# A change to a kernel

A Trainium2 kernel in raw Bass. Each change is traced through the code before it is run; then its result is given, and at the end why.

## The inputs

From the reference program:

~~~python
D_MODEL = 1024
BATCH = 1
SEQ = 256
DEPTH = 2
GRID_W = 64
CTX_LEN = 256
NORM_EPS = 1e-6
N_MOD = 6
HEAD_DIM = 64
N_Q_HEADS = 8
N_KV_HEADS = 2
GROUP = N_Q_HEADS // N_KV_HEADS
ATTN_W = N_Q_HEADS * HEAD_DIM
KV_W = N_KV_HEADS * HEAD_DIM
Q_BLOCK = 128
ROPE_THETA = 10000.0
HYENA_W = D_MODEL // 4
HYENA_SHORT = 3
HYENA_BANDS = 16
HYENA_EMB = 1 + 2 * HYENA_BANDS
HYENA_FFN = 64
HYENA_FAST_DECAY = 0.3
HYENA_SLOW_DECAY = 1.5
HYENA_TARGET = 1e-2
CONF_W = D_MODEL // 4
CONF_K = 31
N_BRANCH = 3
K_OFF = ATTN_W
HY_OFF = K_OFF + 2 * KV_W
CF_OFF = HY_OFF + 3 * HYENA_W
G_OFF = CF_OFF + 2 * CONF_W
IN_W = G_OFF + N_BRANCH * D_MODEL
N_EXPERTS = 16
N_GROUPS = 4
TOPK_GROUPS = 1
TOP_K = 2
EXPERT_FF = D_MODEL // 2
kernel_name = "hybrid_gated_attn_hyena_conformer_moe"
F32 = jnp.float32
~~~

The reference program's inputs, by name, type and shape:

~~~text
x: float32 [1, 256, 1024]
c: float32 [1, 1024]
ctx: float32 [1, 256, 1024]
c_ctx: float32 [1024]
w_mod: float32 [2, 1024, 6144]
b_mod: float32 [2, 6144]
g_norm1: float32 [2, 1024]
g_norm2: float32 [2, 1024]
w_in: float32 [2, 1024, 5120]
q_norm: float32 [2, 64]
k_norm: float32 [2, 64]
hy_short_w: float32 [2, 3, 768]
hy_short_b: float32 [2, 768]
hy_w1: float32 [2, 33, 64]
hy_b1: float32 [2, 64]
hy_w2: float32 [2, 64, 64]
hy_b2: float32 [2, 64]
hy_w3: float32 [2, 64, 512]
hy_freq: float32 [2, 64]
hy_bias: float32 [2, 256]
cf_dw_w: float32 [2, 31, 256]
cf_dw_b: float32 [2, 256]
cf_ln_g: float32 [2, 256]
cf_ln_b: float32 [2, 256]
p_attn: float32 [2, 512, 1024]
p_hyena: float32 [2, 256, 1024]
p_conv: float32 [2, 256, 1024]
w_out: float32 [2, 1024, 1024]
w_router: float32 [1024, 16]
b_router: float32 [16]
w_exp_gate: float32 [2, 16, 1024, 512]
w_exp_up: float32 [2, 16, 1024, 512]
w_exp_down: float32 [2, 16, 512, 1024]
~~~

## The kernel

This version passes the check below. Parts that the changes do not touch are left out, as marked.

~~~python
import math
from contextlib import ExitStack
import numpy as np
import concourse.bass as bass
from concourse import mybir
TABLES, TABLE_COLS = {}, 0
for _name, _n in (("ident", 128), ("ones", 128), ("headmean", 128), ("before", 128), ("iota", 128), ("rot", 128),
                  ("headsum", 2), ("fold", 2), ("first", 36), ("cosT", 256), ("sinT", 256)):
    TABLES[_name] = (TABLE_COLS, _n)
    TABLE_COLS += -(-_n // 8) * 8
def shape_constants(seq, hyena_w):
    f = np.float32
# ... lines 13 to 15 left out
    row, col = (t // 64)[:, None] * inv, (t % 64)[:, None] * inv
# ... lines 17 to 29 left out
    feat = np.concatenate([tl, np.cos(fr * w), -np.sin(fr * w)], axis=-1)
    lo, hi = math.log(1e-2) / 1.5, math.log(1e-2) / 0.3
    deltas = np.tile(np.linspace(lo, hi, hyena_w), 2)
    decay = np.exp(-tl * np.abs(deltas))
    tile2 = lambda a: np.ascontiguousarray(a.reshape(2, 128, -1).transpose(1, 0, 2)).reshape(128, -1)
# ... lines 35 to 46 left out
    for name, (c, n) in TABLES.items():
        packed[:, c:c + n] = tables[name]
    return {
# ... lines 50 to 56 stand in the diff
    L, D = a["w_mod"].shape[0], a["w_mod"].shape[1]
    def blocks(w, n):
        k, cols = w.shape[1] // P, w.shape[2]
        return w.reshape(L, k, P, cols // n, n).transpose(0, 3, 2, 1, 4).reshape(L, cols // n, P, k * n)
    def rows(w):
        return w.reshape(L, -1, P)
    def short(w):
        return np.concatenate([w, np.zeros_like(w)], axis=1)[:, None, :]
# ... lines 65 to 83 left out
def hybrid_backbone(nc, A, out):
    f32, f32r, i32 = mybir.dt.float32, mybir.dt.float32r, mybir.dt.int32
    ALU, ACT, AX = mybir.AluOpType, mybir.ActivationFunctionType, mybir.AxisListType
    MUL, ADD, SUB = ALU.mult, ALU.add, ALU.subtract
    P = 128
    KT, TOK = A["xT"].shape[1], A["xT"].shape[2]
    SEQ, D = TOK // 2, KT * P
    DEPTH, NE, FF = A["expert"].shape[0], A["expert"].shape[1], D // 2
# ... lines 92 to 94 left out
    RING = 3
    BIG = 1.0e30
    NI = NE + (2 * TOK - 1) // P
    TWO_PI_HI, TWO_PI_LO, ROUND = 6.28125, 2 * math.pi - 6.28125, 1.5 * 2.0 ** 23
    PI = 3.1415925
    LAYER_SEMS = (
        "hn", "mean_sq", "root",
        "H_ok", "U", "Y", "aT", "a_hi", "a_lo", "act_a", "affin", "cf_mean", "cf_n", "cf_o",
# ... lines 103 to 115 stand in the diff
    for j in range(8):
        units += [("in", j), ("mod", 16 + j)]
    FIRST_GATE = len(units)
# ... lines 119 to 123 left out
    at = {u: n for n, u in enumerate(units)}
    n_tiles = {"mod": 1, "in": 2, "gate": 2, "proj_h": 8, "proj_a": 4, "proj_c": 8, "out": 2}
    first_tile, total = [], 0
    for kind, _ in units:
# ... lines 128 to 130 left out
        kind, j = units[n]
        if kind in ("in", "gate"):
# ... lines 133 to 143 left out
    with ctx:
        base = [-(-nc.sbuf_base // 64) * 64]
        LIMIT = nc.sbuf_usable_end
        def at_byte(name, shape, dt, off):
            size = 4 * int(np.prod(shape[1:]))
            assert off + size <= LIMIT, (name, off + size - LIMIT)
            return nc.alloc_sbuf_tensor_at(name, shape, dt, offset=off)
# ... lines 151 to 163 left out
        ident, ones, headmean, before, iota, rot, headsum, fold, first, cosT, sinT = (
# ... lines 165 to 175 left out
        CONV = region(4)
        conv = at_byte("conv", [P, 2, TOK], f32, CONV)
        R1, R2, R3, R4 = region(16), region(16), region(16), region(16)
        R5, R6, R7, R8 = region(8), region(8), region(8), region(8)
        R9, RK, RV = region(12), region(4), region(2)
        K = 1024
        xT = at_byte("xT", [P, KT, TOK], f32, R7)
        h_hi, h_lo = at_byte("h_hi", [P, KT, TOK], f32r, R1), at_byte("h_lo", [P, KT, TOK], f32r, R2)
# ... lines 184 to 193 left out
        feat = at_byte("feat", [33, SEQ], f32, CONV)
# ... lines 195 to 200 left out
        decay = at_byte("decay", [P, 2, 512], f32, R4)
# ... lines 202 to 223 left out
        oh_hi, oh_lo = at_byte("oh_hi", [P, 2, TOK], f32r, R7), at_byte("oh_lo", [P, 2, TOK], f32r, R7 + 4 * K)
        gsig = at_byte("gsig", [P, 2, TOK], f32, R3 + 12 * K)
        probs = at_byte("probs", [P, 3, 512], f32, R9)
        pT = at_byte("pT", [P, 3, 512], f32, R9 + 6 * K)
        oa_hi, oa_lo = at_byte("oa_hi", [P, 4, TOK], f32r, R5), at_byte("oa_lo", [P, 4, TOK], f32r, R6)
        csq = at_byte("csq", [P, 2, TOK], f32, R9)
# ... lines 230 to 253 stand in the diff
        yrow = at_byte("yrow", [P, D], f32, R6 + 4 * K)
        HU, EW, EP = UE // 2, 12, 6
        stage_b = at_byte("stage_b", [P, 4 * HU], f32, R3)
# ... lines 257 to 264 left out
        mask_sums = at_byte("mask_sums", [P, 5 * NE], f32, R9 + 11 * K)
        lgT = at_byte("lgT", [NE, TOK], f32, R9 + 9 * K)
        comb = at_byte("comb", [P, 2, D], f32, R3 + 8 * K)
# ... lines 268 to 273 stand in the diff
        numbers = sorted(x.num for x in sems.values())
        assert numbers == list(range(numbers[0], numbers[0] + len(numbers)))
        def sem(l, name):
            if name in LAYER_SEMS:
                return sems[name]
            if (l, name) not in sems:
                sems[l, name] = ctx.enter_context(nc.semaphore(f"{name}_{l}"))
            return sems[l, name]
        class Program:
            def __init__(self, eng, name):
                self.eng, self.steps, self.count = eng, sem("all", name), 0
            def step(self, ins):
                self.count += 1
                ins.then_inc(self.steps, 1)
            def sync(self):
                self.eng.wait_ge(self.steps, self.count)
            def then(self, ins):
                self.step(ins)
                self.sync()
# ... lines 293 to 297 left out
        def filter_loads(eng, l):
            def load(l, name, dst, src):
                eng.dma_start(dst, src).then_inc(sem(l, name), 16)
# ... lines 301 to 306 left out
        def _(sp):
            def load(l, name, dst, src):
                sp.dma_start(dst, src).then_inc(sem(l, name), 16)
            for l in range(DEPTH):
                def unit(l, n):
                    if n >= RING:
                        sp.wait_ge(sem(l, "hi"), n - RING + 1)
                        sp.wait_ge(sem(l, "lo"), n - RING + 1)
                    sp.dma_start(stage[n % RING][:, :], unit_source(l, n)).then_inc(sem("all", f"w{n % RING}"), 16)
                T = span(l)
                S = lambda name, l=l: sem(l, name)
                if l > 0:
                    sp.wait_ge(sem("all", "layer_done"), l)
                    sp.sem_inc(sem("all", "passed"), 1)
                    filter_loads(sp, l)
                for n in range(NU):
                    if l == 0 or n >= RING:
                        unit(l, n)
                    if n == RING - 1:
                        load(l, "fil2_in", decay[:, :, :], A["c_decay"])
# ... lines 327 to 336 stand in the diff
                        load(l, "tab_in", fwd[:, :, :, :], A["c_fwd"])
                        load(l, "tab_in", inv[:, :, :, :], A["c_inv"])
                sp.wait_ge(sem(l, "lo"), NU)
                def expert_unit(e, i, j):
                    sp.wait_ge(S("e_lo"), i * EW + j + 1)
                    if j == 8:
                        sp.sem_inc(sem("all", "passed"), 1)
                    src = A["expert"][l, bass.ds(e, 1), j, :, :].rearrange("a p n -> p (a n)")
                    sp.dma_start(estage(j), src).then_inc(S(f"ew{j}"), 16)
# ... lines 346 to 354 stand in the diff
                for j in range(6):
                    expert_unit(0, 0, j)
# ... lines 357 to 369 stand in the diff
                    for n in range(RING):
                        unit(l + 1, n)
                sp.sem_inc(sem("all", "engine_done"), 1)
                sp.wait_ge(sem("all", "layer_done"), l + 1)
            sp.wait_ge(sem("all", "rows_out"), 2 * 16)
        @block.gpsimd
        def _(pool):
            def load(l, name, dst, src):
                pool.dma_start(dst, src).then_inc(sem(l, name), 16)
            for l in range(DEPTH):
                T = span(l)
                S = lambda name, l=l: sem(l, name)
                if l > 0:
                    pool.wait_ge(sem("all", "layer_done"), l)
                    pool.sem_inc(sem("all", "passed"), 1)
                HALF = KT * TOK // 2
                pool.wait_ge(S("zr"), first_tile[at["gate", 0]])
                pool.wait_ge(S("spill"), 16)
                load(l, "x_back", xT[:, 0:KT // 2, :], x_spill[:, 0:HALF])
                for t in range(KT):
                    pool.wait_ge(S("m_hi"), t + 1)
                    nc.gpsimd.tensor_tensor(m_lo[:, t, 0:T], merged[:, t, 0:T], m_hi[:, t, 0:T].bitcast(f32), SUB).then_inc(S("m_lo"), 1)
                pool.wait_ge(S("zr"), first_tile[at["out", 0]])
# ... lines 393 to 399 stand in the diff
                        pool.indirect_dma_start(
                            out=yg[:, t, c, :], out_offset=None, in_=y_rows,
                            in_offset=bass.IndirectOffsetOnAxis(ap=rowid[:, 2 * t + c:2 * t + c + 1], axis=0),
                        ).then_inc(S(f"yg{t // 2}"), 16)
                pool.sem_inc(sem("all", "engine_done"), 1)
        @block.scalar
        def _(act):
            a = Program(act, "act_steps")
            def fn(out_, in_, f, **kw):
                return nc.scalar.activation(out_, in_, f, **kw)
            def load(l, name, dst, src):
                act.dma_start(dst, src).then_inc(sem(l, name), 16)
            for l in range(DEPTH):
# ... lines 413 to 417 left out
                def split(n):
                    act.wait_ge(sem("all", f"w{n % RING}"), 16 * (l * len(range(n % RING, NU, RING)) + n // RING + 1))
                    if n >= RING:
                        act.wait_ge(S("zr"), first_tile[n - RING + 1])
                    fn(whi[n % RING][:, :], stage[n % RING][:, :], ACT.Copy).then_inc(S("hi"), 1)
# ... lines 423 to 426 left out
                if l > 0:
                    act.wait_ge(sem("all", "layer_done"), l)
                    act.sem_inc(sem("all", "passed"), 1)
# ... lines 430 to 436 left out
                    act.wait_ge(sem("all", "c_in"), 32)
                    fn(ccol_s[:, :], ccol[:, :], ACT.Silu).then_inc(sem("all", "c_silu"), 1)
                    act.wait_ge(sem("all", "c_silu"), 1)
                    act.wait_ge(sem("all", "cst_zero"), 1)
                    fn(cst[:, :, 0:2], ccol_s[:, :].rearrange("p (s k) -> p k s", s=2), ACT.Copy).then_inc(sem("all", "c_hi"), 1)
# ... lines 442 to 450 left out
                for n, (kind, j) in enumerate(units):
# ... lines 452 to 468 left out
                                act.wait_ge(sem("all", "x_in"), 16)
# ... lines 470 to 556 left out
                    if 1 <= i <= NH and NS == 2:
                        act.wait_ge(S("pT"), NF * i)
                        fn(pT[:, 2, :], bank[5][:, :], ACT.Copy).then_inc(S("pT_act"), 1)
                    if 0 <= i < NH:
                        act.wait_ge(S("nmax"), i + 1)
                        if i >= 1:
                            act.wait_ge(S("pT"), NF * i)
# ... lines 564 to 569 left out
                    if 1 <= i <= NH:
                        if i % 2 == 0:
                            act.wait_ge(S("pv"), i)
                            fn(oa_hi[:, i // 2 - 1, 0:T], bank[7][:, 0:T], ACT.Copy).then_inc(S("oa_hi"), 1)
# ... lines 574 to 580 left out
                    if n == at["gate", 10]:
                        for t in range(2):
# ... lines 583 to 586 left out
                            fn(oc_hi[:, t, 0:T], co[:, t, 0:T], ACT.Copy).then_inc(S("oc_hi"), 1)
                    if kind == "proj_c":
                        for t in range(KT):
                            act.wait_ge(S("mg_c"), t + 1)
                            fn(m_hi[:, t, 0:T], merged[:, t, 0:T], ACT.Copy).then_inc(S("m_hi"), 1)
                squares(KT - 2, KT)
                act.wait_ge(S("mean_sq"), 5)
                fn(rs[:, 0:T], rs[:, 0:T], ACT.Sqrt).then_inc(S("root"), 1)
                act.wait_ge(S("zr"), total)
# ... lines 596 to 620 stand in the diff
                    fn(half_unit(whi, j % EP), estage(j), ACT.Copy).then_inc(S("e_hi"), 1)
                def gathered(i):
                    act.wait_ge(S("e_used"), i * EW - 4 + EP)
# ... lines 624 to 632 stand in the diff
                    for c in range(2):
                        ins = fn(yrow[:, c * 512:(c + 1) * 512], bank[6 + c][:, :], ACT.Copy)
                    ins.then_inc(S("e_yev"), 1)
                def item(i, more):
# ... lines 637 to 640 left out
                    fn(act_s[:, :], bank[0][:, :], ACT.Silu).then_inc(S("silu"), 1)
                    esplit(i, 10)
                    esplit(i, 11)
                    if more:
                        esplit(i + 1, 0)
                        gathered(i + 1)
# ... lines 647 to 662 stand in the diff
                y_evac(last + 1)
                act.sem_inc(sem("all", "engine_done"), 1)
                if l == DEPTH - 1:
                    for t in range(2):
                        act.wait_ge(S("x_moe"), (t + 1) * KT)
                        act.dma_start(out[:, :, t * P:(t + 1) * P], xT[:, :, t * P:(t + 1) * P]).then_inc(sem("all", "rows_out"), 16)
                    act.wait_ge(sem("all", "rows_out"), 32)
        @block.vector
        def _(dve):
            v = Program(dve, "dve_steps")
            V = nc.vector
            def tt(o, x, y, op):
                return V.tensor_tensor(o, x, y, op)
            def ts(o, x, s1, s2, op0, op1=None):
                return V.tensor_scalar(o, x, s1, s2, op0, op1) if op1 is not None else V.tensor_scalar(o, x, s1, None, op0)
# ... lines 678 to 684 stand in the diff
                T = span(l)
                NS = seqs(l)
# ... lines 687 to 690 left out
                def split(n):
                    dve.wait_ge(S("hi"), n + 1)
                    if n >= RING:
                        dve.wait_ge(S("zr"), first_tile[n - RING + 1])
                    tt(wlo[n % RING][:, :], stage[n % RING][:, :], whi[n % RING][:, :].bitcast(f32), SUB).then_inc(S("lo"), 1)
# ... lines 696 to 714 left out
                def inverse_rms(name, T_, bnk):
                    dve.wait_ge(S(f"{name}_stat"), KT)
                    ts(rs[:, 0:T_], bnk[:, 0:T_], 1.0 / D, EPS, MUL, ADD).then_inc(S("mean_sq"), 1)
# ... lines 718 to 720 left out
                    dve.wait_ge(sem("all", "layer_done"), l)
                    dve.sem_inc(sem("all", "passed"), 1)
                dve.sem_inc(S("glu_free"), 1)
                if l == 0:
                    dve.wait_ge(sem("all", "c_hi"), 1)
                    tt(cst[:, :, 2:4], ccol_s[:, :].rearrange("p (s k) -> p k s", s=2), cst[:, :, 0:2].bitcast(f32), SUB).then_inc(sem("all", "c_lo"), 1)
# ... lines 727 to 750 left out
                for n, (kind, j) in enumerate(units):
# ... lines 752 to 779 left out
                    if n == at["mod", 19]:
                        dve.wait_ge(S("f_mm"), 6)
                        v.step(V.tensor_copy(H[:, 0, :, :].rearrange("p f n -> p (f n)"), bank[3][:, :]))
                        V.tensor_copy(H[:, 1, :, :].rearrange("p f n -> p (f n)"), bank[4][:, :]).then_inc(S("H_ok"), 1)
                    if 1 <= n - H_SLOT <= KT:
                        k = n - H_SLOT
                        dve.wait_ge(S("h_hi"), k)
                        tt(h_lo[:, k - 1, :], hm[:, (k - 1) % 2, :], h_hi[:, k - 1, :].bitcast(f32), SUB).then_inc(S("h_lo"), 1)
                    if kind == "in" and j < 2:
                        for t in range(2):
                            i = 2 * j + t
                            dve.wait_ge(S(f"zf{(m + t) % 2}"), (m + t) // 2 + 1)
                            if i == 0:
                                dve.wait_ge(S("h_lo"), KT)
                            ts(q[:, i, 0:T], zraw[:, i, 0:T], vcol(94), None, MUL).then_inc(S("q_g"), 1)
                    if n == Q_SLOT:
                        dve.wait_ge(S("q_stat"), 1)
                        NQ = NT * NH
                        fl = rsq[:, :, :].rearrange("p t h -> p (t h)")
                        ts(fl[:, 0:NQ], bank[5][:, 0:NQ], 1.0, 64.0 * EPS, MUL, ADD).then_inc(S("mean_sq"), 1)
                    if n == Q_SLOT + 1:
                        dve.wait_ge(S("root"), 2)
                        v.then(V.reciprocal(fl[:, 0:NQ], fl[:, 0:NQ]))
                        for i in range(4):
                            dve.wait_ge(S("q_rot"), 4)
                            dve.wait_ge(S("q_g"), i + 1)
                            v.then(tt(ropet[:, i % 2, :], bank[2 + i // 2][:, (i % 2) * SEQ:(i % 2 + 1) * SEQ], sinT[:, :], MUL))
                            v.then(tt(q[:, i, 0:SEQ], q[:, i, 0:SEQ], cosT[:, :], MUL))
                            tt(q[:, i, 0:SEQ], q[:, i, 0:SEQ], ropet[:, i % 2, :], ADD).then_inc(S("q_ok"), 1)
                    if n == K_SLOT:
                        dve.wait_ge(S("k_stat"), 1)
                        ts(krs[:, :], bank[4][:, :], EPS, None, ADD).then_inc(S("mean_sq"), 1)
                    if n == K_SLOT + 1:
# ... lines 813 to 815 left out
                        ts(kraw[:, :], kraw[:, :], vcol(95), None, MUL).then_inc(S("k_g"), 1)
                    if n == KROT_SLOT + 1:
                        dve.wait_ge(S("k_rot"), 1)
# ... lines 819 to 826 stand in the diff
                                if (g, h) != (1, 1):
                                    v.step(ins)
                        ins.then_inc(S("k_ok"), 1)
                    if kind == "in" and 3 <= j < 6:
                        for t in range(2):
# ... lines 832 to 837 left out
                            stt(dst[:, :, 0:SEQ - 1], src[:, :, 1:SEQ], vcol(64 + 12 + i), dst[:, :, 0:SEQ - 1], MUL, ADD).then_inc(S("short"), 1)
                        if j == 5:
                            for t in range(2):
                                dve.wait_ge(S("short"), 5 + t)
                                tt(zhy[:, 2 + t, 0:T], zhy[:, 4 + t, 0:T], zhy[:, 2 + t, 0:T], MUL).then_inc(S("u"), 1)
                    if n == U_SLOT:
                        dve.wait_ge(S("uT"), 2)
                        V.tensor_copy(urow[:, 1, 0:T], bank[6][:, 0:T]).then_inc(S("u_dve"), 1)
# ... lines 846 to 896 left out
                        V.tensor_copy(pT[:, 1, :], bank[6][:, :]).then_inc(S("pT_dve"), 1)
# ... lines 898 to 910 left out
                    if 1 <= i <= NH and i % 2 == 0:
                        dve.wait_ge(S("oa_hi"), i // 2)
                        tt(oa_lo[:, i // 2 - 1, 0:T], bank[7][:, 0:T], oa_hi[:, i // 2 - 1, 0:T].bitcast(f32), SUB).then_inc(S("oa_lo"), 1)
                    if at["in", 7] <= n < at["gate", 8] and n + 1 != at["proj_h", 0] and taps_done < 31:
                        more = 2 if n < FIRST_GATE else 4
                        taps(taps_done, taps_done + more)
                        taps_done = min(31, taps_done + more)
                        if taps_done == 31:
                            dve.sem_inc(S("conv_ok"), 1)
                    if n == at["gate", 8]:
                        dve.wait_ge(S("cf_mean"), 1)
                        for t in range(2):
                            stt(conv[:, t, 0:T], bank[5][:, 0:T], -1.0 / 256, conv[:, t, 0:T], MUL, ADD).then_inc(S("cf_xc"), 1)
                    if n == at["gate", 9]:
                        dve.wait_ge(S("cf_var"), 1)
                        ts(crs[:, 0:T], bank[6][:, 0:T], 1.0 / 256, EPS, MUL, ADD).then_inc(S("mean_sq"), 1)
# ... lines 927 to 930 left out
                    if n == at["gate", 10]:
                        for t in range(2):
                            dve.wait_ge(S("oc_hi"), t + 1)
                            tt(oc_lo[:, t, 0:T], co[:, t, 0:T], oc_hi[:, t, 0:T].bitcast(f32), SUB).then_inc(S("oc_lo"), 1)
# ... lines 935 to 946 left out
                dve.sem_inc(S("e_lo"), EW)
                def esplit(i, j):
# ... lines 949 to 965 stand in the diff
                aff = rt[:, 0, 0:W]
                e3 = lambda x: x.rearrange("p (t e) -> p t e", e=NE)
                row = lambda i: rt[:, i, 0:W]
# ... lines 969 to 1007 left out
                ins.then_inc(S("routed"), 1)
                for c in range(2):
                    v.then(tt(row(6), aff, row(3 + c), MUL))
                    v.then(V.reduce_sum(tokv[:, 1 + c, 0:NT], e3(row(6)), AX.X))
                v.then(tt(tokv[:, 3, 0:NT], tokv[:, 1, 0:NT], tokv[:, 2, 0:NT], ADD))
# ... lines 1013 to 1020 stand in the diff
                for c in range(2, TOK // P):
                    v.then(stt(chunks[:, :], counts, float(c * P), chunks[:, :], ALU.is_gt, ADD))
                v.then(V.memset(ends[:, :, :], 0.0))
# ... lines 1024 to 1031 left out
                v.then(V.reduce_sum(item_f[:, :], before_end[:, :, :], AX.X))
                v.then(V.tensor_copy(items_i[0:1, 0:NI], item_f[0:1, :]))
                ts(items_i[0:1, NI:NI + 1], end[0:1, NE - 1:NE], -1.0, None, ADD).then_inc(S("items_ok"), 1)
# ... lines 1035 to 1069 stand in the diff
                    dve.wait_ge(S("e_used"), i * EW + 8 + EP)
                    tt(act_a[:, :], act_s[:, :], bank[1][:, :], MUL).then_inc(S("act_a"), 1)
                    if more:
                        esplit(i + 1, 0)
                    dve.wait_ge(S("a_hi"), i + 1)
                    tt(a_lo[:, :, :].rearrange("p k n -> p (k n)"), bank[0][:, :], a_hi[:, :, :].rearrange("p k n -> p (k n)").bitcast(f32), SUB).then_inc(S("a_lo"), 1)
# ... lines 1076 to 1097 stand in the diff
                dve.wait_ge(S("y_out"), (last + 3) * 16)
                dve.sem_inc(S("rows_ok"), 1)
                for t in range(NT + 1):
                    if t < NT:
# ... lines 1102 to 1105 left out
                        stt(comb[:, t % 2, :], yg[:, t, 1, :], tokv[:, 2, t:t + 1], comb[:, t % 2, :], MUL, ADD).then_inc(S("combined"), 1)
                    if t >= 1:
                        u = t - 1
                        dve.wait_ge(S("combT"), u + 1)
                        for k in range(KT):
                            b = 2 * (u % 2) + k // 4
                            c_ = slice(u * P, (u + 1) * P)
                            stt(xT[:, k, c_], bank[b][:, (k % 4) * P:(k % 4 + 1) * P], shift(5, k, u // 2), xT[:, k, c_], MUL, ADD).then_inc(S("x_moe"), 1)
                dve.wait_ge(S("x_moe"), NT * KT)
                dve.sem_inc(S("moe_x"), 1)
                if l < DEPTH - 1:
                    dve.wait_ge(sem("all", "engine_done"), 4 * (l + 1))
                    dve.sem_clear(range(numbers[0], numbers[-1] + 1)).then_inc(sem("all", "layer_done"), 1)
                else:
                    dve.sem_inc(sem("all", "layer_done"), 1)
        @block.tensor
        def _(pe):
            MM = nc.tensor.matmul
            def T_(o, i, n=P):
                return nc.tensor.transpose(o, i, ident[0:n, 0:n])
            pe.wait_ge(sem("all", "const_in"), 2 * 16)
            for l in range(DEPTH):
# ... lines 1128 to 1134 left out
                    pe.wait_ge(sem("all", "layer_done"), l)
                    pe.sem_inc(sem("all", "passed"), 1)
# ... lines 1137 to 1145 left out
                def mod_columns(jj):
# ... lines 1147 to 1150 left out
                    for c in range(2):
                        col = (2 * jj + c) * 2
# ... lines 1153 to 1159 left out
                for n, (kind, j) in enumerate(units):
                    m = first_tile[n]
                    unit_ready(n)
                    hi, lo = unit_view(whi[n % RING], n), unit_view(wlo[n % RING], n)
# ... lines 1164 to 1166 left out
                            pe.wait_ge(sem("all", "c_lo"), 1)
# ... lines 1168 to 1304 left out
                    if 0 <= i < NH:
# ... lines 1306 to 1318 left out
                        ins.then_inc(S("score"), 1)
                    if 1 <= i <= NH:
                        if NS == 2:
                            pe.wait_ge(S("pT_act"), NS * (i - 1) + 1)
# ... lines 1323 to 1325 left out
                            ins.then_inc(S("pT"), 1)
# ... lines 1327 to 1334 left out
                        pe.wait_ge(S("pT_act"), NS * (i - 1) + 1)
                        pe.wait_ge(S("pT_dve"), i)
                        for kt in range(4):
                            ins = MM(o[:, 0:SEQ], vv(kt), pT[:, kt // 2, (kt % 2) * 256:(kt % 2 + 1) * 256], start=(kt == 0), stop=(kt == 3))
                        if NS == 2:
                            pe.wait_ge(S("pT_act"), NS * i)
                            for kt in range(2):
                                ins = MM(o[:, SEQ:TOK], vv(2 + kt), pT[:, 2, kt * 256:(kt + 1) * 256], start=(kt == 0), stop=(kt == 1))
                        ins.then_inc(S("pv"), 1)
# ... lines 1344 to 1348 left out
                    if n == at["gate", 9]:
                        pe.wait_ge(S("cf_sq"), 2)
                        for t in range(2):
                            ins = MM(bank[6][:, 0:T], ones[:, :], csq[:, t, 0:T], start=(t == 0), stop=(t == 1))
# ... lines 1353 to 1359 stand in the diff
                    ins = MM(bank[7][0:NE, 0:T], wr[:, k, :], h2T[:, k, 0:T], start=(k == 0), stop=(k == KT - 1))
                    if k < 4:
                        for t in range(NT):
                            row = T_(row_bank(t)[:, k * P:(k + 1) * P], h2T[:, k, t * P:(t + 1) * P])
                            if k == 3:
                                row.then_inc(S("rows"), 1)
# ... lines 1366 to 1372 stand in the diff
                    if t == 0:
                        pe.wait_ge(S("lgT"), 1)
                        for tt_ in range(NT):
                            ins = T_(bank[7][:, tt_ * NE:(tt_ + 1) * NE], lgT[:, tt_ * P:(tt_ + 1) * P], NE)
                        ins.then_inc(S("logits"), 1)
                pe.wait_ge(S("routed"), 1)
                MM(bank[7][:, 0:NT * NE], before[:, :], rt[:, 5, 0:NT * NE], start=True, stop=False)
# ... lines 1380 to 1403 stand in the diff
                    for j in range(8):
                        pe.wait_ge(S("e_lo"), i * EW + j + 1 + EW)
                        hi = half_unit(whi, j % EP).rearrange("p (k n) -> p k n", k=2)
                        lo = half_unit(wlo, j % EP).rearrange("p (k n) -> p k n", k=2)
                        for k in range(2):
                            kk = 2 * (j % 4) + k
                            o = bank[j // 4][:, :]
                            MM(o, xg_hi[:, kk, :], hi[:, k, :], start=(kk == 0), stop=False)
                            MM(o, xg_hi[:, kk, :], lo[:, k, :], start=False, stop=False)
                            ins = MM(o, xg_lo[:, kk, :], hi[:, k, :], start=False, stop=(kk == KT - 1))
# ... lines 1414 to 1430 stand in the diff
                    for j in range(8, EW):
                        pe.wait_ge(S("e_lo"), i * EW + j + 1 + EW)
                        hi, lo = half_unit(whi, j % EP), half_unit(wlo, j % EP)
                        kk = j - 8
                        for c in range(2):
                            o = bank[6 + c][:, :]
                            cc = slice(c * 512, (c + 1) * 512)
                            MM(o, a_hi[:, kk, :], hi[:, cc], start=(kk == 0), stop=False)
# ... lines 1439 to 1448 stand in the diff
                for t in range(NT):
                    pe.wait_ge(S("combined"), t + 1)
                    if t >= 2:
                        pe.wait_ge(S("x_moe"), (t - 1) * KT)
# ... lines 1453 to 1456 left out
                pe.sem_inc(sem("all", "engine_done"), 1)
# ... lines 1458 to 1480 left out
~~~

## The check

Each version is built for the chip and then run in the instruction-level simulator with its race detector on. The run must end, and the outputs must be finite and agree with the reference within bounds. A version can fail by a data race, a semaphore race, a deadlock, NaN or inf, wrong values, a read of memory that it has not written, or a refusal by the build. The simulator fills memory that was never written with NaN and refuses most reads of bytes that still belong to an earlier tile.

## Change 1, to the kernel above

~~~diff
--- before.py
+++ after.py
@@ -50,7 +50,7 @@
         "c_tables": packed,
         "c_fwd": np.concatenate([tile2(cc), tile2(ss)], axis=1),
         "c_inv": np.concatenate([tile2(cc.T / seq), tile2(ss.T / seq)], axis=1),
-        "c_feat": feat.T, "c_decay": tile2(decay),
+        "c_feat": feat.T, "c_decay": tile2(decay), "c_zero": np.zeros((128, 4 * hyena_w)),
     }, f
 def weight_layouts(a):
     P = 128
@@ -103,13 +103,13 @@
         "cf_sq", "cf_var", "cf_xc", "combT", "lg", "lgT", "combined", "conv_ok", "e_hi", "e_lo",
         "e_used", "e_yev", "ew0", "ew1", "ew2", "ew3", "ew4", "ew5", "ew6", "ew7", "ew8", "ew9", "ew10", "ew11",
         "exp", "f_abs", "f_arg", "f_mm", "f_raw", "f_sd", "f_sin",
-        "g_cols", "g_rows", "glu_free", "glu_ok", "h2", "h_hi", "h_lo", "hi",
+        "g_cols", "glu_free", "glu_ok", "h2", "h_hi", "h_lo", "hi",
         "hm", "hy_o", "k_g", "k_ok", "k_rot", "k_sq", "k_stat", "lo", "logits", "m_hi",
         "m_lo", "mg_a", "mg_c", "mg_h", "mod_done", "modcol", "moe_x", "n1_sq", "n1_stat", "n2_sq", "n2_stat", "nmax", "oa_hi", "oa_lo", "oc_hi", "oc_lo",
-        "oh_hi", "oh_lo", "pT", "pT_act", "pT_dve", "pick", "places", "probs", "pv", "q_g", "q_ok", "q_rot", "q_sq", "q_stat", "items_ok", "routed",
-        "row_hi", "row_lo", "rows", "rows_ok", "score", "short", "silu", "tab_in", "u", "uT",
+        "oh_hi", "oh_lo", "pT", "pT_act", "pT_dve", "places", "probs", "pv", "q_g", "q_ok", "q_rot", "q_sq", "q_stat", "items_ok", "routed",
+        "row_a", "row_d", "rows", "rows_ok", "rowid_ok", "scattered", "xload", "score", "short", "silu", "tab_in", "u", "uT",
         "u_act", "u_dve", "v_ok", "vrows",
-        "x_moe", "xg_hi", "xg_lo", "xr_a", "xr_d", "y_hy", "y_out", "zf0", "zf1",
+        "x_moe", "xg_hi", "xg_lo", "y_hy", "y_out", "zf0", "zf1",
         "zr", "fil_in", "fil2_in", "spill",
     )
     units = [("mod", j) for j in range(16)]
@@ -230,24 +230,20 @@
         crs = at_byte("crs", [P, TOK], f32, R9 + 4 * K)
         co = at_byte("co", [P, 2, TOK], f32, R9 + 6 * K)
         oc_hi, oc_lo = at_byte("oc_hi", [P, 2, TOK], f32r, R8), at_byte("oc_lo", [P, 2, TOK], f32r, R8 + 4 * K)
-        t_hi, t_lo = at_byte("t_hi", [P, 4, D], f32r, R1), at_byte("t_lo", [P, 4, D], f32r, R2)
+        trow = at_byte("trow", [P, 4, D], f32, R1)
         h2T = at_byte("h2T", [P, KT, TOK], f32, R3)
         wr = at_byte("wr", [P, KT, NE], f32, R9)
         rt = at_byte("rt", [P, 14, 64], f32, R9 + 512)
         grp = at_byte("grp", [P, 8, 16], f32, R9 + 512 + 3584)
-        posm = at_byte("posm", [P, 4, NI + 1], f32, R9 + 5 * K)
         tokv = at_byte("tokv", [P, 6, 4], f32, R9 + 5 * K + 512)
         rowid = at_byte("rowid", [P, 8], i32, R9 + 6 * K)
         chunks, starts = at_byte("chunks", [P, NE], f32, R9 + 6 * K + 64), at_byte("starts", [P, NE], f32, R9 + 6 * K + 128)
         ends = at_byte("ends", [P, 2, 8 + NE], f32, R9 + 6 * K + 192)
-        item_base = at_byte("item_base", [P, NI + 1], f32, R9 + 6 * K + 384)
         item_f = at_byte("item_f", [P, NI], f32, R9 + 6 * K + 512)
         items_i = at_byte("items_i", [1, NI + 1], i32, R9 + 6 * K + 640)
         before_end = at_byte("before_end", [P, NI, NE], f32, R9 + 7 * K)
         xpick = at_byte("xpick", [P, D], f32, RK)
-        zero_rows = at_byte("zero_rows", [P, D], f32, RK)
         xg_hi, xg_lo = at_byte("xg_hi", [P, KT, P], f32r, R4), at_byte("xg_lo", [P, KT, P], f32r, R4 + 4 * K)
-        pick = at_byte("pick", [P, 4, P], f32r, R4 + 8 * K)
         act_s = at_byte("act_s", [P, FF], f32, R4 + 10 * K)
         act_a = at_byte("act_a", [P, FF], f32, R4 + 12 * K)
         a_hi, a_lo = at_byte("a_hi", [P, 4, P], f32r, R5), at_byte("a_lo", [P, 4, P], f32r, R5 + 2 * K)
@@ -268,6 +264,7 @@
         bank = [ctx.enter_context(nc.psum_tensor(f"bank{i}", [P, 512], f32)) for i in range(8)]
         x_spill = nc.dram_tensor("x_spill", (P, KT * TOK), f32, kind="Internal").ap()
         y_rows = nc.dram_tensor("y_rows", ((NI + 1) * P, D), f32, kind="Internal").ap()
+        x_rows = nc.dram_tensor("x_rows", ((NI + 1) * P, D), f32, kind="Internal").ap()
         def row_bank(b):
             return bank[b % 7]
         sems = {name: ctx.enter_context(nc.semaphore(name)) for name in LAYER_SEMS}
@@ -327,10 +324,11 @@
                         load(l, "fil2_in", fwd0[:, :, :, :], A["c_fwd"])
                     if n == 6:
                         load(l, "spill", x_spill, xT[:, :, :].rearrange("p k n -> p (k n)"))
-                    if l == 0 and n == at["in", 1]:
-                        sp.wait_ge(sem("all", "zeros"), 1)
-                        for b in range(NE + 1, NI + 1):
-                            load("all", "y_zeroed", y_rows[b * P:(b + 1) * P, :], zero_rows[:, :])
+                    if l == 0 and at["in", 1] <= n < at["in", 1] + NI:
+                        b = n - at["in", 1] + 1
+                        load("all", "rows_zeroed", x_rows[b * P:(b + 1) * P, :], A["c_zero"])
+                        if b > NE:
+                            load("all", "rows_zeroed", y_rows[b * P:(b + 1) * P, :], A["c_zero"])
                     if n == at["in", 3]:
                         sp.wait_ge(sem(l, "spill"), 16)
                         sp.wait_ge(sem(l, "h_lo"), KT)
@@ -346,9 +344,17 @@
                 def y_out(i):
                     sp.wait_ge(S("e_yev"), i + 1)
                     sp.dma_start(y_rows[bass.ds(i * P, P), :], yrow[:, :]).then_inc(S("y_out"), 16)
-                def second_half(e, i):
+                def load_rows(i):
+                    if isinstance(i, int) and i == 0:
+                        sp.wait_ge(S("scattered"), 2 * (T // P) * 16)
+                    else:
+                        sp.wait_ge(S("g_cols"), i * 2)
+                    sp.dma_start(xpick[:, :], x_rows[bass.ds((i + 1) * P, P), :]).then_inc(S("xload"), 16)
+                def second_half(e, i, more):
                     for j in range(6, 10):
                         expert_unit(e, i, j)
+                    if more:
+                        load_rows(i + 1)
                     y_out(i)
                     for j in range(10, EW):
                         expert_unit(e, i, j)
@@ -357,13 +363,14 @@
                 sp.wait_ge(S("rows"), 2 * (T // P))
                 sp.wait_ge(S("items_ok"), 1)
                 last = sp.value_load(items_i[0:1, NI:NI + 1], min_val=NE - 1, max_val=NI - 1)
+                load_rows(0)
                 with sp.Fori(0, last) as i:
                     e = sp.value_load(items_i[0:1, bass.ds(i, 1)], min_val=0, max_val=NE - 1)
                     e_next = sp.value_load(items_i[0:1, bass.ds(i + 1, 1)], min_val=0, max_val=NE - 1)
-                    second_half(e, i)
+                    second_half(e, i, True)
                     for j in range(6):
                         expert_unit(e_next, i + 1, j)
-                second_half(NE - 1, last)
+                second_half(NE - 1, last, False)
                 y_out(last + 1)
                 if l < DEPTH - 1:
                     sp.wait_ge(S("e_lo"), last * EW + 2 * EW)
@@ -393,7 +400,16 @@
                 load(l, "x_back2", xT[:, KT // 2:, :], x_spill[:, HALF:])
                 load(l, "x_back2", wr[:, :, :], A["router"])
                 if l == 0:
-                    pool.wait_ge(sem("all", "y_zeroed"), (NI - NE) * 16)
+                    pool.wait_ge(sem("all", "rows_zeroed"), (2 * NI - NE) * 16)
+                pool.wait_ge(S("rowid_ok"), 1)
+                pool.wait_ge(S("row_a"), T // P)
+                pool.wait_ge(S("row_d"), T // P)
+                for t in range(T // P):
+                    for c in range(2):
+                        pool.indirect_dma_start(
+                            out=x_rows, out_offset=bass.IndirectOffsetOnAxis(ap=rowid[:, 2 * t + c:2 * t + c + 1], axis=0),
+                            in_=trow[:, t, :], in_offset=None,
+                        ).then_inc(S("scattered"), 16)
                 pool.wait_ge(S("rows_ok"), 1)
                 for t in range(T // P):
                     for c in range(2):
@@ -596,25 +612,25 @@
                 act.sem_inc(S("e_hi"), EW)
                 act.sem_inc(S("y_out"), 16)
                 NT = T // P
-                def rows_high(b):
+                def rows_out_(b):
                     t, c = b % NT, b // NT
                     act.wait_ge(S("rows"), b + 1)
-                    fn(t_hi[:, t, c * 512:(c + 1) * 512], row_bank(b)[:, :], ACT.Copy).then_inc(S("row_hi"), 1)
+                    fn(trow[:, t, c * 512:(c + 1) * 512], row_bank(b)[:, :], ACT.Copy).then_inc(S("row_a"), 1)
                 for k in range(KT):
                     act.wait_ge(S("hn"), KT + k + 1)
                     for s in range(NS):
                         c = slice(s * SEQ, (s + 1) * SEQ)
                         fn(h2T[:, k, c], hn[:, k % 2, c], ACT.Identity, scale=amp[:, 1, k, s:s + 1],
                            bias=modT[:, 48 + 2 * k + s:49 + 2 * k + s]).then_inc(S("h2"), 1)
-                    if 4 <= k < 4 + NT:
-                        rows_high(k - 4)
+                    if 4 <= k < 4 + NT and k % 2 == 0:
+                        rows_out_(k - 4)
                 act.wait_ge(S("lg"), 1)
                 fn(lgT[:, 0:T], bank[7][0:NE, 0:T], ACT.Copy).then_inc(S("lgT"), 1)
-                rows_high(NT)
+                rows_out_(NT)
                 act.wait_ge(S("logits"), 1)
                 fn(rt[:, 0, 0:NT * NE], bank[7][:, 0:NT * NE], ACT.Sigmoid).then_inc(S("affin"), 1)
-                for b in range(NT + 1, 2 * NT):
-                    rows_high(b)
+                for b in range(NT + 2, 2 * NT, 2):
+                    rows_out_(b)
                 def esplit(i, j):
                     act.wait_ge(S(f"ew{j}"), (i + 1) * 16)
                     act.wait_ge(S("e_used"), i * EW + j + 1)
@@ -624,9 +640,6 @@
                     for c in range(2):
                         act.wait_ge(S("g_cols"), i * 2 + c + 1)
                         fn(xg_hi[:, 4 * c:4 * c + 4, :].rearrange("p k n -> p (k n)"), bank[4 + c][:, :], ACT.Copy).then_inc(S("xg_hi"), 1)
-                def picked(i):
-                    act.wait_ge(S("g_rows"), i * 2 + 3)
-                    fn(xpick[:, 0:512], bank[2][:, :], ACT.Copy).then_inc(S("xr_a"), 1)
                 def y_evac(i):
                     act.wait_ge(S("y_out"), i * 16 + 16)
                     act.wait_ge(S("e_used"), i * EW + EP)
@@ -647,16 +660,13 @@
                     act.wait_ge(S("aT"), i + 1)
                     fn(a_hi[:, :, :].rearrange("p k n -> p (k n)"), bank[0][:, :], ACT.Copy).then_inc(S("a_hi"), 1)
                     if more:
-                        picked(i + 2)
                         for j in range(1, 6):
                             esplit(i + 1, j)
                 for j in range(6):
                     esplit(0, j)
                 act.wait_ge(S("items_ok"), 1)
                 last = act.value_load(items_i[0:1, NI:NI + 1], min_val=NE - 1, max_val=NI - 1)
-                picked(0)
                 gathered(0)
-                picked(1)
                 with act.Fori(0, last) as i:
                     item(i, True)
                 item(last, False)
@@ -678,7 +688,6 @@
             def stt(o, x, s, y, op0, op1):
                 return V.scalar_tensor_tensor(out=o, in0=x, scalar=s, in1=y, op0=op0, op1=op1)
             V.memset(cst[:, :, :].bitcast(f32), 0.0).then_inc(sem("all", "cst_zero"), 1)
-            V.memset(zero_rows[:, :], 0.0).then_inc(sem("all", "zeros"), 1)
             v.then(V.memset(glu[:, :, :, :], 0.0))
             dve.wait_ge(sem("all", "const_in"), 2 * 16)
             for l in range(DEPTH):
@@ -819,8 +828,6 @@
                         v.then(tt(ropet[:, 0, :], bank[4][:, 0:SEQ], sinT[:, :], MUL))
                         v.then(tt(kraw[:, 0:SEQ], kraw[:, 0:SEQ], cosT[:, :], MUL))
                         v.then(tt(kraw[:, 0:SEQ], kraw[:, 0:SEQ], ropet[:, 0, :], ADD))
-                        if l == 0:
-                            dve.wait_ge(sem("all", "y_zeroed"), (NI - NE) * 16)
                         for g in range(2):
                             for h in range(2):
                                 ins = V.tensor_copy(kd[64 * h:64 * h + 64, g, :], kraw[64 * g:64 * g + 64, :])
@@ -949,17 +956,17 @@
                     dve.wait_ge(S("e_hi"), i * EW + j + 1 + EW)
                     dve.wait_ge(S("e_used"), i * EW + j + 1)
                     tt(half_unit(wlo, j % EP), estage(j), half_unit(whi, j % EP).bitcast(f32), SUB).then_inc(S("e_lo"), 1)
-                def rows_low(b):
+                def rows_out_(b):
                     t, c = b % NT, b // NT
-                    dve.wait_ge(S("row_hi"), b + 1)
-                    tt(t_lo[:, t, c * 512:(c + 1) * 512], row_bank(b)[:, :], t_hi[:, t, c * 512:(c + 1) * 512].bitcast(f32), SUB).then_inc(S("row_lo"), 1)
+                    dve.wait_ge(S("rows"), b + 1)
+                    V.tensor_copy(trow[:, t, c * 512:(c + 1) * 512], row_bank(b)[:, :]).then_inc(S("row_d"), 1)
                 inverse_rms("n2", T, bank[2])
                 for k in range(KT):
                     if k >= 2:
                         dve.wait_ge(S("h2"), NS * (k - 1))
                     tt(hn[:, k % 2, 0:T], xT[:, k, 0:T], rs[:, 0:T], MUL).then_inc(S("hn"), 1)
-                for b in range(NT):
-                    rows_low(b)
+                for b in range(1, NT, 2):
+                    rows_out_(b)
                 W = NT * NE
                 dve.wait_ge(sem("all", "c_in"), 32)
                 dve.wait_ge(S("affin"), 1)
@@ -1013,8 +1020,8 @@
                 v.then(V.reciprocal(tokv[:, 3, 0:NT], tokv[:, 3, 0:NT]))
                 for c in range(2):
                     v.then(tt(tokv[:, 1 + c, 0:NT], tokv[:, 1 + c, 0:NT], tokv[:, 3, 0:NT], MUL))
-                for b in range(NT, 2 * NT):
-                    rows_low(b)
+                for b in range(NT + 1, 2 * NT, 2):
+                    rows_out_(b)
                 dve.wait_ge(S("places"), 1)
                 counts = bank[7][:, 64:64 + NE]
                 v.then(ts(chunks[:, :], counts, float(P), 1.0, ALU.is_gt, ADD))
@@ -1035,35 +1042,21 @@
                 st = starts[:, :].unsqueeze(1).to_broadcast([P, NT, NE])
                 v.then(ts(e3(row(6)), st, float(P), None, MUL))
                 v.then(tt(row(7), row(6), bank[7][:, 0:W], ADD))
-                v.step(V.memset(posm[:, :, :], 0.0))
-                v.then(ts(item_base[:, :], iota[:, 0:NI + 1], float(P), -1.0, MUL, ADD))
-                ib = item_base[:, :].unsqueeze(1).to_broadcast([P, NT, NI + 1])
-                rel = rt[:, 8:10, :].rearrange("p a n -> p (a n)")[:, 0:NT * (NI + 1)].rearrange("p (t i) -> p t i", t=NT)
                 for c in range(2):
                     v.then(tt(row(6), row(7), row(3 + c), MUL))
                     v.then(V.reduce_sum(tokv[:, 4 + c, 0:NT], e3(row(6)), AX.X))
-                    v.then(tt(rel, tokv[:, 4 + c, 0:NT].unsqueeze(2).to_broadcast([P, NT, NI + 1]), ib, SUB))
-                    v.then(stt(rel, rel, float(P), rel, ALU.is_le, MUL))
-                    v.then(stt(posm[:, 0:NT, :], rel, 0.0, posm[:, 0:NT, :], ALU.max, ADD))
-                    v.then(ts(rowid[:, c:c + 2 * NT - 1:2], tokv[:, 4 + c, 0:NT], float(P), None, ADD))
-                v.then(ts(posm[:, :, :], posm[:, :, :], -1.0, None, ADD))
-                def picks(i, col):
-                    dve.wait_ge(S("g_rows"), i * 2 + 2)
-                    for t in range(NT):
-                        ins = ts(pick[:, t, :], iota[:, :], posm[:, t, col], None, ALU.is_equal)
-                    ins.then_inc(S("pick"), 1)
+                    ins = ts(rowid[:, c:c + 2 * NT - 1:2], tokv[:, 4 + c, 0:NT], float(P), None, ADD)
+                    if c == 0:
+                        v.then(ins)
+                    else:
+                        ins.then_inc(S("rowid_ok"), 1)
                 def gathered(i, c):
                     dve.wait_ge(S("xg_hi"), i * 2 + c + 1)
                     dst = xg_lo[:, 4 * c:4 * c + 4, :].rearrange("p k n -> p (k n)")
                     hi = xg_hi[:, 4 * c:4 * c + 4, :].rearrange("p k n -> p (k n)").bitcast(f32)
                     tt(dst, bank[4 + c][:, :], hi, SUB).then_inc(S("xg_lo"), 1)
-                def picked(i):
-                    dve.wait_ge(S("g_rows"), i * 2 + 4)
-                    V.tensor_copy(xpick[:, 512:1024], bank[3][:, :]).then_inc(S("xr_d"), 1)
                 def item(i, more):
                     esplit(i, 6)
-                    if more:
-                        picks(i + 2, bass.ds(i + 2, 1))
                     for j in range(7, EW):
                         esplit(i, j)
                     dve.wait_ge(S("silu"), i + 1)
@@ -1076,22 +1069,14 @@
                     if more:
                         gathered(i + 1, 0)
                         gathered(i + 1, 1)
-                        esplit(i + 1, 1)
-                        picked(i + 2)
-                        for j in range(2, 6):
+                        for j in range(1, 6):
                             esplit(i + 1, j)
                 dve.wait_ge(S("items_ok"), 1)
                 last = dve.value_load(items_i[0:1, NI:NI + 1], min_val=NE - 1, max_val=NI - 1)
-                picks(0, slice(0, 1))
-                for j in range(2):
+                for j in range(6):
                     esplit(0, j)
-                picked(0)
-                picks(1, slice(1, 2))
                 gathered(0, 0)
                 gathered(0, 1)
-                picked(1)
-                for j in range(2, 6):
-                    esplit(0, j)
                 with dve.Fori(0, last) as i:
                     item(i, True)
                 item(last, False)
@@ -1353,7 +1338,6 @@
                         ins.then_inc(S("cf_var"), 1)
                 square_sums(KT - 2, KT)
                 pe.sem_inc(S("e_used"), EP)
-                pe.sem_inc(S("g_rows"), 2)
                 pe.wait_ge(S("x_back2"), 32)
                 for k in range(KT):
                     pe.wait_ge(S("h2"), NS * (k + 1))
@@ -1366,7 +1350,7 @@
                 ins.then_inc(S("lg"), 1)
                 for t in range(NT):
                     if NT + t >= 7:
-                        pe.wait_ge(S("row_lo"), 1)
+                        pe.wait_ge(S("row_a"), 1)
                     for k in range(4):
                         row = T_(row_bank(NT + t)[:, k * P:(k + 1) * P], h2T[:, 4 + k, t * P:(t + 1) * P])
                     row.then_inc(S("rows"), 1)
@@ -1380,24 +1364,15 @@
                 MM(bank[7][:, 0:NT * NE], ones[:, :], mask_sums[:, 0:NT * NE], start=False, stop=True)
                 ins = MM(bank[7][:, 64:64 + NE], ones[:, :], mask_sums[:, NT * NE:(NT + 1) * NE], start=True, stop=True)
                 ins.then_inc(S("places"), 1)
-                pe.wait_ge(S("row_lo"), 2 * NT)
+                pe.wait_ge(S("row_a"), NT)
+                pe.wait_ge(S("row_d"), NT)
                 pe.wait_ge(S("items_ok"), 1)
                 last = pe.value_load(items_i[0:1, NI:NI + 1], min_val=NE - 1, max_val=NI - 1)
-                def pick_rows(i, q0, q1):
-                    for q_ in range(q0, q1):
-                        c, t, part = q_ // (2 * NT), q_ // 2 % NT, q_ % 2
-                        if q_ == 0:
-                            pe.wait_ge(S("pick"), i + 1)
-                        ins = MM(bank[2 + c][:, :], pick[:, t, :], (t_hi, t_lo)[part][:, t, c * 512:(c + 1) * 512],
-                                 start=(t + part == 0), stop=(t == NT - 1 and part == 1))
-                        if t == NT - 1 and part == 1:
-                            ins.then_inc(S("g_rows"), 1)
                 def pick_columns(i, c):
-                    pe.wait_ge(S(("xr_a", "xr_d")[c]), i + 1)
+                    pe.wait_ge(S("xload"), (i + 1) * 16)
                     for k in range(4):
                         ins = T_(bank[4 + c][:, k * P:(k + 1) * P], xpick[:, (4 * c + k) * P:(4 * c + k + 1) * P])
                     ins.then_inc(S("g_cols"), 1)
-                GSTEPS = (0, 0, 0, 0, 2, 4, 6, 8, 12) if NT == 4 else (0, 0, 0, 0, 0, 0, 0, 1, 4)
                 def item(i, more):
                     pe.wait_ge(S("xg_hi"), i * 2 + 2)
                     pe.wait_ge(S("xg_lo"), i * 2 + 2)
@@ -1414,17 +1389,10 @@
                         ins.then_inc(S("e_used"), 1)
                         if more and j < 2:
                             pick_columns(i + 1, j)
-                        if more and j == 3:
-                            pe.wait_ge(S("xr_a"), i + 2)
-                            pe.wait_ge(S("xr_d"), i + 2)
-                        if more:
-                            pick_rows(i + 2, GSTEPS[j], GSTEPS[j + 1])
                     pe.wait_ge(S("act_a"), i + 1)
                     for k in range(4):
                         ins = T_(bank[0][:, k * P:(k + 1) * P], act_a[:, k * P:(k + 1) * P])
                     ins.then_inc(S("aT"), 1)
-                    if more:
-                        pick_rows(i + 2, GSTEPS[8], 4 * NT)
                     pe.wait_ge(S("a_hi"), i + 1)
                     pe.wait_ge(S("a_lo"), i + 1)
                     pe.wait_ge(S("e_yev"), i + 1)
@@ -1439,10 +1407,8 @@
                             MM(o, a_hi[:, kk, :], lo[:, cc], start=False, stop=False)
                             ins = MM(o, a_lo[:, kk, :], hi[:, cc], start=False, stop=(kk == 3))
                         ins.then_inc(S("e_used"), 1)
-                pick_rows(0, 0, 4 * NT)
                 pick_columns(0, 0)
                 pick_columns(0, 1)
-                pick_rows(1, 0, 4 * NT)
                 with pe.Fori(0, last) as i:
                     item(i, True)
                 item(last, False)
~~~

### Trace

1. The hunks.
- Constants: adds `c_zero`, zeros of shape [128, 4·256] = [128, 1024].
- `LAYER_SEMS`: drops `g_rows`, `pick`, `row_hi`, `row_lo`, `xr_a`, `xr_d`. Adds `row_a`, `row_d`, `rowid_ok`, `scattered`, `xload`.
- SBUF: `trow` f32 at R1 replaces `t_hi`/`t_lo`. `posm`, `item_base`, `zero_rows` and `pick` go.
- DRAM: new `x_rows`, (NI+1)·128 rows.
- SP: zero fills on `rows_zeroed`; `load_rows` writes `xpick`, raises `xload`.
- Pool: indirect scatter from `trow` into `x_rows` by `rowid`, raises `scattered`.
- ACT and DVE: `rows_out_` split by the parity of b; `picked` and `picks` go; `rowid_ok` is raised.
- PE: waits on `row_a`, `row_d`, `xload`; `pick_rows` goes.

2. Numbers. TOK = 512, NE = 16, NI = 16 + 1023//128 = 23. NT is 4 or 2, the two cases that the old `GSTEPS` covered. Both row tensors have blocks 0..23.

3. Zero fill. b runs 1..23, which gives 23 DMAs into `x_rows`, plus 7 into `y_rows` for b = 17..23. The total is 30. Pool waits `(2 * NI - NE) * 16` = 30·16, which matches and is the full count. Do 23 units follow `at["in", 1]` = 18? The units are 16 + 16 = 32 before the gates; `at["gate", 10]` implies at least 11 gates, so NU ≥ 43 and n = 18..40 all exist. The destination [128, 1024] matches `c_zero`. The lines that declare the inputs from the constants are left out.

4. Is the fill ordered before its users? The scatter follows Pool's `rows_zeroed` wait. `load_rows(0)` waits on `scattered`, which carries that order to SP. The `y_out` DMAs come later in SP's stream, so they are also ordered after the `y_rows` zeroing. Block 0 of `x_rows` is never zeroed. Loads read block i+1 ≥ 1 and `rowid` adds P, so block 0 is never touched. The last load reads block last+1 ≤ 23, which is in bounds.

5. Row evacuation, NT = 4. ACT takes b = 0, 2 (k = 4, 6), then `rows_out_(NT)` = 4, then `range(6, 8, 2)` = 6, so `row_a` reaches 4. DVE takes 1, 3, 5, 7, so `row_d` reaches 4. With NT = 2, ACT takes 0, 2 and DVE takes 1, 3. Every b is covered once, and the waits for `T // P` and `NT` are full counts. The banks b % 7 are 0, 2, 4, 6 for ACT and 1, 3, 5, 0 for DVE. Can bank 0 collide? PE writes b = 7 only after `pe.wait_ge(S("row_a"), 1)`, and ACT's first increment is b = 0. DVE reads b = 7 after `rows` ≥ 8. That closes bank 0. `trow` takes the same R1 bytes as `t_hi`, and its writes sit behind the `rows` wait that guarded `t_hi`.

6. Does the interleaving deadlock? ACT at k = 4 waits for `rows` ≥ 1, which PE raises at k = 3 after `h2` ≥ 4·NS. DVE's first `rows_out_` comes after all `hn` are issued. `lgT` comes before `rows_out_(NT)`, and `rows` ≥ NT+1 is raised before PE waits on `lgT`. No cycle forms.

7. Scatter. It waits on `rowid_ok`, raised by the c = 1 write. The c = 0 write completed earlier through `v.then`. It also waits on both row counts. Each DMA needs unique indices: the Trainium skill, "DMA: Bandwidth & Descriptors", says that a repeated destination index keeps one writer only. `rowid` is start·128 + place + 128, and a token's two experts differ, so rows are distinct provided that places are unique. The old one-hot `pick` needed that same property, and the lines that form the places are partly left out. Can the eight scatters be taken as conflicting, since each names all of `x_rows`? The rows they write are disjoint, so no byte is written twice. `scattered` is waited only at 2·NT·16, the full count.

8. `xpick` write against PE reads. Load i ≥ 1 waits for `g_cols` ≥ 2i, meaning `pick_columns(i-1, 0..1)` have finished reading. PE reads load i after `xload` ≥ (i+1)·16. Load i+1 cannot be issued before those reads finish, so only one load is in flight and the count is unambiguous. Trips: i = 0 waits for 16; item 0 waits for 32; the last in-loop item waits for (last+1)·16, and last+1 loads are issued in all. `xpick` lies over RK and RV. Load 0 follows `scattered`, then `rows`, which comes after attention on PE.

9. Where is load i+1 issued relative to its consumer? PE's `item(i)` calls `pick_columns(i + 1, j)` at j = 0, right after the j = 0 matmuls, and it blocks on `xload` ≥ (i+2)·16. SP issues `load_rows(i + 1)` inside `second_half(e, i, True)`, after `expert_unit(e, i, j)` for j = 6..9. Each of those waits `S("e_lo")` ≥ 12i + j + 1. `e_lo` starts at 12 and rises by one per DVE `esplit`, so unit (i, j) needs split number 12i + j − 11, which is esplit(i−1, j). For j = 9 that is esplit(i−1, 9), finished during item i−1 with `e_used` ≥ 12(i−1) + 10. No part of item i is needed. At i = 0 the thresholds 7..10 are below 12 and pass at once.

10. What else precedes the load in SP's order? Trip i−1 has `y_out(i-1)`, waiting for `e_yev` ≥ i, then units (i−1, 10..11) and (i, 0..5). The latter need esplit(i−1, 0..5), long done. `e_yev` ≥ i comes from `y_evac(i-1)`, which waits for `e_used` ≥ 12(i−1) + 6, the end of item i−2. PE itself needs that same count inside item i−1. The `g_cols` ≥ 2i+2 wait is met by `pick_columns(i, ·)` in item i−1, or in the prologue for i = 0. All of it precedes PE's item i, so there is no cycle.

11. Prologue. SP issues units (0, 0..5) and waits for `rows` and `items_ok`, then `scattered`. The scatter needs DVE's `rowid_ok`, which comes before DVE's `esplit(0, ·)`. DVE now runs esplit(0, 0..5) before `gathered(0, ·)`. Those need `e_hi` and `e_used` ≥ 1..6, met by the initial EP = 6. ACT also splits six before `gathered(0)`. PE then transposes on `xload` ≥ 16.

12. Banks 4 and 5. PE's first write follows `row_a` and `row_d` ≥ NT. Later writes follow `xg_hi` and `xg_lo` ≥ 2i+2. The removed waits guarded `pick`, banks 2 and 3, and the ACT and DVE halves of `xpick`. All of those are gone. The dropped DVE `y_zeroed` wait guarded `zero_rows` at RK, which no longer exists.

13. Layer change. Layer 1 scatters over rows that layer 0 loaded. Every load was awaited by PE on `xload` before `engine_done`, and the scatters were awaited by SP. Pool passes `layer_done` first. All new semaphores are at rest when they are cleared. Unused slots hold zeros or finite layer-0 rows. Their results land in `y_rows` rows that `rowid` does not name. The gathered rows are now exact f32.

14. Weighing. No certain fault appears. The riskiest new access is the load of `x_rows` after eight indirect scatters, closed by `sp.wait_ge(S("scattered"), 2 * (T // P) * 16)`. Next is the reuse of `xpick`, closed by the `g_cols` wait. The remaining doubt lies in how the scatter's footprint is accounted and in the unprinted input lines. The forecast is a pass.

Verdict before the run: it passes the check (chance of passing: 77 in 100).

### Result

The version failed with a semaphore race.

~~~text
SemaphoreRace: Pool (I-10469) drains, which waits for semaphore $198 scattered to reach 192, the software DGE's count for the DMAs it queued on it, but the semaphore is at 64 after being decremented or cleared without a dma_reset: on hardware Pool is still waiting (dma_reset the semaphore before clearing it).
~~~

## Why change 1 failed

Another version passed the same check. Against the failing version:

~~~diff
--- before.py
+++ after.py
@@ -107,7 +107,7 @@
         "hm", "hy_o", "k_g", "k_ok", "k_rot", "k_sq", "k_stat", "lo", "logits", "m_hi",
         "m_lo", "mg_a", "mg_c", "mg_h", "mod_done", "modcol", "moe_x", "n1_sq", "n1_stat", "n2_sq", "n2_stat", "nmax", "oa_hi", "oa_lo", "oc_hi", "oc_lo",
         "oh_hi", "oh_lo", "pT", "pT_act", "pT_dve", "places", "probs", "pv", "q_g", "q_ok", "q_rot", "q_sq", "q_stat", "items_ok", "routed",
-        "row_a", "row_d", "rows", "rows_ok", "rowid_ok", "scattered", "xload", "score", "short", "silu", "tab_in", "u", "uT",
+        "row_a", "row_d", "rows", "rows_ok", "rowid_ok", "xload", "score", "short", "silu", "tab_in", "u", "uT",
         "u_act", "u_dve", "v_ok", "vrows",
         "x_moe", "xg_hi", "xg_lo", "y_hy", "y_out", "zf0", "zf1",
         "zr", "fil_in", "fil2_in", "spill",
~~~

The change puts `"scattered"` into `LAYER_SEMS` and raises it from `pool.indirect_dma_start(...).then_inc(S("scattered"), 16)`, a software-DGE DMA. Between layers DVE runs `dve.sem_clear(range(numbers[0], numbers[-1] + 1))`, which covers every name in that list.

The counts fit NT = 4, then NT = 2. Layer 0 queues 8 scatters, 8·16 = 128, and the clear returns the semaphore to 0. Layer 1 queues 4, so it ends at 64. The software DGE's total is 128 + 64 = 192, which Pool's drain (I-10469, likely the one that ends Pool's stream) waits for and never sees.

The rule comes from the message: such a semaphore needs a `dma_reset` before it is cleared. The clear also stands in the passing kernel. There Pool's DMA semaphores (`x_back`, `x_back2`, `yg{t // 2}`) are outside `LAYER_SEMS`, so `sem` allocates one per layer, outside `numbers`.

The repair deletes `"scattered"` from the list. Each layer then gets its own semaphore, outside the range that the printed `dve.sem_clear` covers, and SP's wait for `2 * (T // P) * 16` still counts from 0. That cures the fault. `xload` stays in the list, raised from SP.

The message says Pool would still be waiting on hardware. A chip was not run.

The trace in hindsight. Step 13 went wrong: "All new semaphores are at rest when they are cleared." That holds for DMAs in flight, since SP had waited for the full 128. The step assumed that any idle semaphore may be cleared, whichever queue raises it. Step 1 recorded both facts, `scattered` added to `LAYER_SEMS` and raised by Pool, but no step joined them or quoted `dve.sem_clear`.

The printed list showed the pattern. DMA semaphores in it, such as `ew0`, `y_out`, `tab_in` and `spill`, are raised by SP's or ACT's DMAs. `x_back`, `x_back2` and the `yg` semaphores, raised by Pool's DMAs, are all absent. `scattered` was the one name to break that split.

These counts stand on recount: NI = 23, 30 zero fills, and the row parities. "Eight scatters" in steps 7 and 14 holds for layer 0 only; layer 1 has four. Step 8 puts `xpick` over RK and RV, but 1024 f32 columns are 4 KiB, which by the sizes of the other regions is RK alone; nothing follows from that slip. Step 14 found no fault and left its doubt on the scatter's footprint and the unprinted input lines, so it missed the clear as well.

To carry over. When a change adds a semaphore to a set that is cleared between layers, check which queue's DMAs raise it. One raised by GpSimd DMAs needs a `dma_reset` before the clear, by the checker's message, or must stay outside the cleared range.
